# A change to a kernel

A Trainium2 kernel in raw Bass. Each change is traced through the code before it is run; then its result is given, and at the end why.

## The inputs

From the reference program:

~~~python
D_MODEL = 1024
BATCH = 1
SEQ = 512
DEPTH = 2
N_META = 16
CHUNK = 64
EPS = 1e-6
HG_HEADS = 4
HG_DIM = 128
HG_WIDTH = HG_HEADS * HG_DIM
RET_HEADS = 4
RET_DK = 32
RET_DV = 64
RET_QK_WIDTH = RET_HEADS * RET_DK
RET_V_WIDTH = RET_HEADS * RET_DV
ROPE_BASE = 10000.0
LRU_WIDTH = 256
LRU_BLOCKS = 4
LRU_BLOCK = LRU_WIDTH // LRU_BLOCKS
LRU_CONV = 4
LRU_C = 8.0
D_MIX = HG_WIDTH + RET_V_WIDTH + LRU_WIDTH
IN_SIZES = (HG_WIDTH, HG_WIDTH, HG_WIDTH, HG_WIDTH,
            RET_QK_WIDTH, RET_QK_WIDTH, RET_V_WIDTH, RET_V_WIDTH,
            LRU_WIDTH, LRU_WIDTH)
IN_COLS = sum(IN_SIZES)
IN_SPLITS = tuple(int(s) for s in np.cumsum(IN_SIZES)[:-1])
D_FF = 2816
FFN_CONV = 3
N_MIXERS = 2
N_ATTN_LAYERS = (DEPTH + 1) // 2
N_GMLP_LAYERS = DEPTH // 2
DIFF_HEADS = 8
DIFF_HEAD_DIM = D_MODEL // DIFF_HEADS // 2
DIFF_V_DIM = 2 * DIFF_HEAD_DIM
DIFF_QK_WIDTH = DIFF_HEADS * 2 * DIFF_HEAD_DIM
DIFF_V_WIDTH = DIFF_HEADS * DIFF_V_DIM
Q_BLOCK = 128
GMLP_GROUPS = 8
def setup_inputs(seed=0):
    out = dict(first_inputs(seed))
    for name, value in second_inputs(seed + 1).items():
        if name != "x":
            out[name + "_2"] = value
    return out
def setup_inputs(seed=0):
    import zlib
    import numpy as np
    out = dict(_drawn_inputs(seed))
    spreads = {}
    factors = {'lru_gate_a_b': 6.231, 'lru_gate_i_b': 4.59}
    for name, (base, spread) in spreads.items():
        noise = np.random.default_rng([zlib.crc32(name.encode()), seed]).standard_normal(out[name].shape)
        drawn = base * np.exp(spread * noise) if base else spread * noise
        out[name] = __import__('jax').numpy.asarray(drawn.astype(out[name].dtype))
    for name, factor in factors.items():
        out[name] = (out[name] * factor).astype(out[name].dtype)
    return out
~~~

## The kernel

This version passes the check below. Parts that the changes do not touch are left out, as marked.

~~~python
from contextlib import ExitStack
import numpy as np
import concourse.bass as bass
from concourse import mybir
F32 = mybir.dt.float32
F32R = mybir.dt.float32r
ALU = mybir.AluOpType
ACT = mybir.ActivationFunctionType
AX = mybir.AxisListType
ds = bass.ds
P = 128
D = 1024
KD = D // P
META, SEQ = 16, 512
T1 = META + SEQ
# ... lines 16 to 26 left out
HH, RH, RDK, RDV = 4, 4, 32, 64
AH, AD = 8, 64
LAM_INIT = 0.8 - 0.6
# ... lines 30 to 32 left out
MIX_TILES = 26
# ... lines 34 to 37 left out
TILE_RQ, TILE_RK, TILE_RV, TILE_LX, TILE_HF, TILE_HQ, TILE_HI, TILE_RG, TILE_LY, TILE_HG = \
    0, 1, 2, 4, 6, 10, 14, 18, 20, 22
TAPS = 4
# ... lines 41 to 60 left out
COL = {key: n for n, key in enumerate(ROWS)}
NROW_TILES = -(-len(ROWS) // P)
# ... lines 63 to 100 left out
    lg = np.log1p(-np.exp2(-5.0 - np.arange(RH)))
    tabs = []
    for sign, scale in ((1, 1.0), (-1, RDK ** -0.5)):
# ... lines 104 to 133 left out
    at, done = {}, 0
    for h, c in counts.items():
        at[h] = steps[done:done + c]
# ... lines 137 to 143 left out
SMALL_AT = (3, 16, 38)
# ... lines 145 to 148 left out
class Signal:
    def __init__(self, sem, events):
        self.sem = sem
        self.place = {e: n + 1 for n, e in enumerate(events)}
    def at(self, *event):
        return self.place[event]
# ... lines 155 to 160 left out
def build(nc, a, out, upto=99):
    ctx = ExitStack()
    with ctx:
        def sb(name, cols, dt=F32):
            return ctx.enter_context(nc.sbuf_tensor(name, [P, cols], dt))
        def sem(name):
            return ctx.enter_context(nc.semaphore(name))
        h = sb("h", KD * T1)
        xhigh = sb("xhigh", KD * T1, F32R)
        xlow = sb("xlow", KD * T1, F32R)
# ... lines 171 to 174 left out
        fresh = sb("fresh", 2 * T1)
        sqr = sb("sqr", 2 * T1)
        acc = sb("acc", T1)
        rstd = sb("rstd", T1)
        par = sb("par", NROW_TILES * P)
# ... lines 180 to 211 left out
        lamv = rg.sb("lamv", 4 * AD)
        rg = Region("mix")
        XP = T1 + TAPS - 1
        hg_gate = rg.sb("hg_gate", HH * T1)
# ... lines 216 to 219 left out
        ret_gate = rg.sb("ret_gate", 2 * T1)
        lru_gate_at = rg.at
        lru_gate = rg.sb("lru_gate", 2 * T1)
        logf_at = rg.at
        logf = rg.sb("logf", HH * T1)
        kk = rg.sb("kk", HH * T1)
        ro = rg.sb("ro", 2 * T1)
        lh = rg.sb("lh", 2 * T1)
        lr = rg.sb("lr", 2 * T1)
# ... lines 229 to 242 left out
        rv = rg.sb("rv", 2 * T1)
        lx = rg.sb("lx", 2 * XP)
        assert rg.at <= ret_gate_at
        rg = Region("mixr", ret_gate_at)
        rq = rg.sb("rq", T1)
        rk = rg.sb("rk", T1)
# ... lines 249 to 251 left out
        cv = rg.sb("cv", 2 * T1)
# ... lines 253 to 259 left out
        assert rg.at <= lev_at + (2 * 7 * 256 + 512) * 4
# ... lines 261 to 267 stand in the diff
        hidh = rg.sb("hidh", HF * T1, F32R)
# ... lines 269 to 281 left out
        at = rg.sb("at", 2 * T2)
# ... lines 283 to 298 left out
        GA = 11
# ... lines 300 to 313 left out
        big = ctx.enter_context(nc.psum_tensor("big", [P, 2048], F32))
        misc = ctx.enter_context(nc.psum_tensor("misc", [P, 2048], F32))
        BANK = 512
# ... lines 317 to 342 left out
        plan = []
# ... lines 344 to 372 left out
        plan = plan[:upto]
        used = [x for ph in plan for x in ph[2:] for x in (x if isinstance(x, list) else [x])]
        for ph in plan:
# ... lines 376 to 382 left out
        norm_of, tile_of, fill_of, unfresh, gain_of, x_of = {}, {}, {}, {}, {}, {}
        norms, tiles, fills, norm_T, wide_of = 0, 0, 0, [], {}
        for n, ph in enumerate(plan):
            T = T1 if n < 3 else TE if n == 3 else T2
            norm_of[n], tile_of[n] = norms, tiles
            fill_of[n] = fills
            if ph[0] == "final":
                continue
            wide_of[norms] = norms - sum(p[0] == "attn" for p in plan[:n])
# ... lines 392 to 402 stand in the diff
                gain_of[n], x_of[n] = ("mix_norm_2", 1), (xhigh, xlow)
            if ph[0] == "mix":
                tiles += MIX_TILES + 2 * KD
                fills += 4
            elif ph[0] == "attn":
# ... lines 408 to 415 left out
        for n, ph in enumerate(plan):
# ... lines 417 to 419 left out
        par_in, tab_in, gatew_in, lam_in, ws_in = [sem(n) for n in ("par_in", "tab_in", "gatew_in", "lam_in", "ws_in")]
        gate_zero, squares_in, par_in_soft = sem("gate_zero"), sem("squares_in"), sem("par_in_soft")
        x_turned, par_turned = sem("x_turned"), sem("par_turned")
        par_ready, small_step = sem("par_ready"), sem("small_step")
        small_act = sem("small_act")
# ... lines 425 to 428 left out
        slab_done, first_half = sem("slab_done"), sem("first_half")
        tile_out = [sem(f"tile_out{n}") for n in range(2)]
# ... lines 431 to 433 left out
        fresh_ready, xhigh_ready, x_ready = sem("fresh_ready"), sem("xhigh_ready"), sem("x_ready")
# ... lines 435 to 440 left out
        L2 = range(2)
        CH = range(len(CHUNKS))
        UN = range(len(UNITS))
        seq = [list(range(2, 2 + len(LEVELS[c > 0]))) + [0, 1] for c, _ in UNITS]
# ... lines 445 to 450 stand in the diff
        every_unit = [(l, u) for l in L2 for u in UN]
        inner_unit = [x for x in every_unit if UNITS[x[1]][0] < len(CHUNKS) - 1]
        every_chunk = [(l, c) for l in L2 for c in CH]
# ... lines 454 to 494 left out
        rgated = Signal(sem("rgated"), pairs)
        lgated = Signal(sem("lgated"), pairs)
        pad_zero = Signal(sem("pad_zero"), [(l,) for l in L2])
        cv_start = Signal(sem("cv_start"), pairs)
# ... lines 499 to 502 left out
        lru_step = Signal(sem("lru_step"), [(l, p, n) for l in L2 for part in (0, 1) for p in range(2)
                                            for n in (range(4) if part == 0 else range(4, 6))])
# ... lines 505 to 519 left out
        def hc(k, T=T1):
            return h[:, ds(k * T1 + (T1 - T), T)]
        def c1(t, k, n=T1, off=0):
            return t[:, ds(k * T1 + off, n)]
        def c2(t, k, n=T2, off=0):
            return t[:, ds(k * T2 + off, n)]
        def pcol(name, l, k=0):
            c = COL[(name, l, k)]
            return par[:, c:c + 1]
        def pdyn(name, l, k):
            return par[:, ds(COL[(name, l, 0)] + k, 1)]
        def wide(ps, slot, T):
            at0 = slot * 1024 + (BANK - parts(T)[0][1] if T > T2 else 0)
            return ps[:, at0:at0 + T]
# ... lines 534 to 538 left out
        S_LB, S_OML, S_OMLS, S_SP, S_NSP, S_GQ, S_SUB, S_NLAM, S_TMP, S_FG = 0, 8, 16, 24, 28, 32, 33, 34, 36, 56
        def sm(c, n=1):
            return small[:, c:c + n]
        def gain(n, k):
            if plan[n - 1][0] == "final":
                return small[:, ds(S_FG + k, 1)]
            return pdyn(*gain_of[n], k)
# ... lines 546 to 635 left out
        def _(eng):
# ... lines 637 to 643 left out
            def high_of(n):
                if n < n_slabs:
                    st = [s for s in stages if s.base <= n < s.base + s.slabs][0]
                    high_part(st, (n - st.base) % 2, (n - st.base) // 2)
# ... lines 648 to 658 left out
            def squares_of(j, k, s, T):
                eng.activation(c1(sqr, s, T), hc(k, T), ACT.Square).then_inc(squared, 1)
            def split_fresh(n, q, dst):
                eng.wait_ge(fresh_ready, q + 1 - unfresh[n])
                n = dst.shape[-1]
                eng.copy(dst, c1(fresh, q % 2, n)).then_inc(xhigh_ready, 1)
            SMALL_EXPS = ((S_TMP, S_TMP, 8), (S_TMP + 8, S_TMP + 8, 4), (S_TMP + 12, S_TMP + 12, 2))
            for k in range(KD):
                eng.wait_ge(h_loaded, k + 1)
# ... lines 668 to 674 stand in the diff
                    return
                T = norm_T[norm_of[m]]
                final = plan[m - 1][0] == "final"
                eng.wait_ge(tile_out[s], tiles_done)
                squares_free(norm_of[m], k)
# ... lines 680 to 702 left out
            def ffn(n, ph):
                T, drop = norm_T[norm_of[n]], norm_T[norm_of[n]] - kept(n)
                j0 = FFN_AT[n]
                for half in range(2):
# ... lines 707 to 709 left out
                    def body(i, ahead):
# ... lines 711 to 713 left out
                        if ph[0] == "cffn":
# ... lines 715 to 724 left out
                            eng.activation(zu[:, drop:T], wide(big, 1, T)[:, drop:T], ACT.Identity,
                                           bias=pdyn("ffn_conv_b", l, NF + f),
                                           scale=pdyn("ffn_conv_w", l, 2 * 2 * NF + NF + f)).then_inc(z_ready, 1)
# ... lines 728 to 745 left out
# ... lines 746 to 773 stand in the diff
                    b = bcum[:, 256 * (u % 2):256 * (u % 2) + nh * w]
                    g0 = steps.index((l, u, 2))
                    if part == 0:
# ... lines 777 to 782 left out
                    for p in range(0, CUT) if part == 0 else range(CUT, len(seq[u])):
# ... lines 784 to 791 left out
                        if j == 1:
                            for n in range(nh):
                                ins = eng.activation(e[:, n * w:(n + 1) * w], b[:, n * w:(n + 1) * w], ACT.Exp,
# ... lines 795 to 841 left out
                def out_high(c):
# ... lines 843 to 845 left out
                    eng.copy(by_chunk(oph, c), src).then_inc(oph_ready.sem, 1)
                def gate_sigmoid(p):
                    for x, (name, dst) in enumerate((("lru_gate_a_b", lr), ("lru_gate_i_b", li))):
                        eng.wait_ge(gated.sem, gated.at(l, p, "ai"[x]))
                        eng.activation(c1(dst, p), wide(misc, x, T1), ACT.Sigmoid, bias=pcol(name, l, p)
                                       ).then_inc(gsig.sem, 1)
                def ret_copy(c):
                    tk, w = CHUNKS[c]
                    at0 = 2 * BANK
# ... lines 855 to 896 stand in the diff
                for i in range(HH):
# ... lines 898 to 913 stand in the diff
                    eng.wait_ge(rgated.sem if j < 2 else lgated.sem, rgated.at(l, j) if j < 2 else lgated.at(l, j - 2))
                    eng.copy(c1(xhigh, 4 + j), c1(ro, j) if j < 2 else c1(lh, j - 2)).then_inc(xhigh_ready, 1)
# ... lines 916 to 931 stand in the diff
# ... lines 932 to 959 left out
            def attn(n, ph):
                first, outa, outb = ph[2], ph[3], ph[4]
                s0, t0, q0 = first.base, tile_of[n], fill_of[n]
                OB, VX = big[:, BANK:2 * BANK], big[:, 3 * BANK:4 * BANK]
                def leave(j):
                    x, m = ATT_TILES[j]
                    src = wide(big, j % 2, T2)
                    eng.wait_ge(slab_done, s0 + j + 1)
                    if x == 2:
                        if m >= 2:
                            eng.wait_ge(vturned, m - 1)
                        eng.copy(c2(vt, m % 2), src).then_inc(tile_out[j % 2], 1)
                        return
                    back = 2 if x else 3
                    if m >= back:
                        eng.wait_ge(ascored, 3 * (m - back + 1))
                    eng.copy(c2(kt, m % 2) if x else c2(qt, m % 3), src)
                    if m:
                        eng.wait_ge(qkms_done, m)
                    eng.activation(c1(sqr, x, T2), src, ACT.Square).then_inc(tile_out[j % 2], 1)
                def exps(i):
# ... lines 981 to 985 left out
                    for y, b in enumerate(bs):
                        L = (b + 1) * P
# ... lines 988 to 1114 left out
            for n, ph in enumerate(plan):
                if ph[0] == "mix":
                    mix(n, ph)
# ... lines 1118 to 1126 stand in the diff
            step = [0]
            def link(ins):
# ... lines 1129 to 1190 stand in the diff
                    eng.wait_ge(root_step, roots[0] * ROOT_STEPS)
                eng.memset(acc[:, 0:T], 0.0).then_inc(summed, 1)
            def add_squares(j, k, s, T):
                eng.wait_ge(squared, 8 * j + k + 1)
                eng.wait_ge(summed, 9 * j + 1 + k)
                eng.tensor_tensor(acc[:, 0:T], acc[:, 0:T], c1(sqr, s, T), ALU.add).then_inc(summed, 1)
            roots = [0]
            def root(dst, src, eps, done, tmp=acc, ahead=None):
# ... lines 1199 to 1201 left out
                def step(m, ins):
# ... lines 1203 to 1216 left out
            def give(q, write):
                if q >= 2:
                    eng.wait_ge(x_ready, q - 1)
                write(q % 2).then_inc(fresh_ready, 1)
            def split_low(q, high, low):
                eng.wait_ge(xhigh_ready, q + 1)
                n = high.shape[-1]
                eng.tensor_tensor(low, c1(fresh, q % 2, n), high.bitcast(F32), ALU.subtract).then_inc(x_ready, 1)
            def norm_root(j, T):
                eng.wait_ge(ms_done, j + 1)
                root(rcol[:, 0:len(blocks(T))], misc[:, 0:len(blocks(T))], EPS, rstd_ready, rcol2)
                eng.wait_ge(rstd_spread, wide_of[j] + 1)
                eng.tensor_copy(rstd[:, 0:T], by_block(misc, 0, T)).then_inc(rstd_wide, 1)
                eng.wait_ge(rstd_wide, wide_of[j] + 1)
            def low_of(n, k, T):
                xh, xl = x_of[n]
                eng.wait_ge(xhigh_ready, fill_of[n] + k + 1)
                eng.scalar_tensor_tensor(out=c1(xl, k, T), in0=hc(k, T), scalar=gain(n, k),
                                         in1=c1(xh, k, T).bitcast(F32), op0=ALU.mult, op1=ALU.subtract
                                         ).then_inc(x_ready, 1)
            def final_root(j):
                step = [0]
# ... lines 1239 to 1249 left out
                eng.tensor_tensor(rcol[:, 8:12], rcol[:, 0:4], rcol[:, 4:8], ALU.mult).then_inc(rstd_ready, 1)
# ... lines 1251 to 1267 stand in the diff
                eng.tensor_copy(hc(k), misc[:, (k % 2) * 1024 + 496:(k % 2) * 1024 + 1024]).then_inc(h_loaded, 1)
            for k in range(KD):
                add_squares(0, k, k % 2, T1)
            eng.wait_ge(par_turned, NROW_TILES)
# ... lines 1272 to 1277 stand in the diff
                halves_done(st, s, i)
                eng.tensor_tensor(hc(2 * i + s, T), wide(big, s, T), hc(2 * i + s, T), ALU.add
                                  ).then_inc(tile_out[s], 1)
# ... lines 1281 to 1325 left out
            def ffn(n, ph):
# ... lines 1327 to 1329 left out
                for half in range(2):
# ... lines 1331 to 1372 left out
                            eng.scalar_tensor_tensor(out=hc(k, T2), in0=hc(k, T2), scalar=pcol("final_norm_g", None, k),
                                                     in1=by_block(misc, 0, T2), op0=ALU.mult, op1=ALU.mult
                                                     ).then_inc(final_done, 1)
                        eng.wait_ge(final_done, KD)
                    repeat(eng, 1, HF, body)
                    residual(down, n, tile0 + 2 * HF, K, scale=None if conv else 0.5, last=half == 1)
            def mix(n, ph):
                l, first, outa, outb = ph[1], ph[2], ph[3], ph[4]
# ... lines 1381 to 1388 stand in the diff
                    b = bcum[:, 256 * (u % 2):256 * (u % 2) + len(heads) * w]
                    if u >= 2:
                        eng.wait_ge(exp_ready.sem, exp_ready.at(l, u - 2, 1))
                    for n, i in enumerate(heads):
                        ins = eng.tensor_tensor_scan(b[:, n * w:(n + 1) * w], one[:, 0:w],
                                                     logf[:, i * T1 + tk:i * T1 + tk + w], 0.0, ALU.mult, ALU.add)
                    ins.then_inc(scanned.sem, 1)
# ... lines 1396 to 1499 left out
                def rope(x):
# ... lines 1501 to 1508 left out
                    eng.tensor_tensor(t[:, :], t[:, :], rtmp[:, 0:T1], ALU.add).then_inc(rope_step.sem, 1)
                def conv(p):
                    eng.wait_ge(cv_start.sem, cv_start.at(l, p))
                    for m in range(TAPS - 1):
                        if m:
                            eng.wait_ge(cv_step.sem, cv_step.at(l, p, m - 1))
                        eng.scalar_tensor_tensor(out=c1(cv, p), in0=lx[:, p * XP + m:p * XP + m + T1],
# ... lines 1516 to 1522 stand in the diff
                def recurrence(p, part):
                    A, TH, I = c1(la, p), c1(lr, p), c1(li, p)
                    def chain(m, ins):
                        ins.then_inc(lru_step.sem, 1)
                        eng.wait_ge(lru_step.sem, lru_step.at(l, p, m))
# ... lines 1528 to 1557 left out
                def ret_carry(c):
# ... lines 1559 to 1561 left out
                        eng.tensor_copy(rstate[:, :], u).then_inc(rstate_ready.sem, 1)
# ... lines 1563 to 1609 stand in the diff
                    eng.tensor_tensor(c1(xlow, 4 + j), c1(ro, j) if j < 2 else c1(lh, j - 2),
                                      c1(xhigh, 4 + j).bitcast(F32), ALU.subtract).then_inc(x_ready, 1)
                for u in range(LAST):
                    select(u)
                    prep(u + 1, 1)
                    if u + 2 <= LAST:
# ... lines 1616 to 1621 stand in the diff
                        eng.wait_ge(gates_ready.sem, gates_ready.at(l, "ret"))
                        for p in range(2):
                            eng.wait_ge(rnormed.sem, rnormed.at(l, p))
                            eng.tensor_tensor(c1(ro, p), c1(ro, p), c1(ret_gate, p), ALU.mult).then_inc(rgated.sem, 1)
                        eng.wait_ge(gates_ready.sem, gates_ready.at(l, "lru"))
                        for p in range(2):
                            eng.tensor_tensor(c1(lh, p), c1(lh, p), c1(lru_gate, p), ALU.mult).then_inc(lgated.sem, 1)
# ... lines 1629 to 1648 left out
            def attn(n, ph):
                first, outa, outb = ph[2], ph[3], ph[4]
                s0, t0, q0 = first.base, tile_of[n], fill_of[n]
                SX, VX = 3 * BANK, big[:, 3 * BANK:4 * BANK]
# ... lines 1653 to 1762 left out
            def gmlp(n, ph):
# ... lines 1764 to 1852 left out
                for m in range(NG - 5, NG):
                    gate(m)
# ... lines 1855 to 1861 stand in the diff
                    continue
                if ph[0] in ("cffn", "ffn"):
                    if plan[n - 1][0] != "final":
                        norm_root(norm_of[n], norm_T[norm_of[n]])
                elif ph[0] == "attn":
                    pass
# ... lines 1868 to 1876 stand in the diff
            ident = square("identity")
            def slab(s, kc, xh, xl, T, slot, x0=0, width=T1, start=True, stop=True, before=None):
# ... lines 1879 to 1900 left out
            def first_pair(st, tile0, T, q0, width=T1, X=None, n=None, spread=True):
                xh, xl = X or (xhigh, xlow)
                for step in range(KD + LAG):
                    if step in (0, LAG):
                        slab_ready(st.base + step // LAG)
                        slot_free(step // LAG, tile0 // 2)
                    if n is not None and step == MEANS_AT:
                        norm_means(n)
                    if n is not None and spread and step == SPREAD_AT:
                        norm_spread(n)
                    if step < KD:
                        eng.wait_ge(x_ready, q0 + step + 1)
                    for s, k in ((0, step), (1, step - LAG)):
                        if not 0 <= k < KD:
                            continue
                        for y, (w, x) in enumerate(((whigh, xh), (whigh, xl), (wlow, xh))):
                            for c, cn in parts(T):
                                mm = eng.matmul(wide(big, s, T)[:, c:c + cn],
                                                w[:, (s * KC + k) * P:(s * KC + k + 1) * P],
                                                x[:, k * width + c:k * width + c + cn],
                                                start=k == 0 and y == 0, stop=k == KD - 1 and y == 2)
                        if k == KD - 1:
                            mm.then_inc(slab_done, 1)
# ... lines 1924 to 1940 left out
            def norm_means(n):
                j = norm_of[n]
                T = norm_T[j]
                eng.wait_ge(summed, 9 * (j + 1))
                mm = column_means(misc, 0, "mean1024", acc, T)
                if plan[n - 1][0] == "final":
                    eng.wait_ge(summed2, 9)
                    mm = column_means(misc, 4, "mean1024", acc2, T)
                mm.then_inc(ms_done, 1)
            def norm_spread(n):
                j = norm_of[n]
                T = norm_T[j]
                eng.wait_ge(rstd_ready, wide_of[j] + 1)
                mm = row_spread(misc, 0, 0, T)
                if plan[n - 1][0] == "final":
                    mm = row_spread(misc, 1, 8, T)
                mm.then_inc(rstd_spread, 1)
# ... lines 1958 to 2016 left out
            def mix(n, ph):
                l, first, outa, outb = ph[1], ph[2], ph[3], ph[4]
                s0, t0, q0 = first.base, tile_of[n], fill_of[n]
                def tile_wait(i):
                    eng.wait_ge(tile_out[i % 2], (t0 + i) // 2 + 1)
                def tile(i):
                    slab_ready(s0 + i)
                    slot_free(i % 2, (t0 + i) // 2)
                    slab(i % 2, KD, xhigh, xlow, T1, i % 2)
# ... lines 2026 to 2155 left out
                def ret_apply(c):
# ... lines 2157 to 2171 left out
                    if c < len(CHUNKS) - 1:
# ... lines 2173 to 2179 stand in the diff
# ... lines 2180 to 2257 left out
            def attn(n, ph):
                first, outa, outb = ph[2], ph[3], ph[4]
                s0, t0, q0 = first.base, tile_of[n], fill_of[n]
                SX, OB, VX = 3 * BANK, big[:, BANK:2 * BANK], big[:, 3 * BANK:4 * BANK]
# ... lines 2262 to 2287 left out
                def tile_wait(j):
                    eng.wait_ge(tile_out[j % 2], (t0 + j) // 2 + 1)
# ... lines 2290 to 2390 left out
            def gmlp(n, ph):
# ... lines 2392 to 2461 left out
                            out_steps(s, half, range(8 * half, 8 * half + 8))
# ... lines 2463 to 2471 stand in the diff
    from concourse.bass_utils import run_bass_kernel_spmd
# ... lines 2473 to 2481 left out
~~~

## The check

Each version is built for the chip and then run in the instruction-level simulator with its race detector on. The run must end, and the outputs must be finite and agree with the reference within bounds. A version can fail by a data race, a semaphore race, a deadlock, NaN or inf, wrong values, a read of memory that it has not written, or a refusal by the build. The simulator fills memory that was never written with NaN and refuses most reads of bytes that still belong to an earlier tile.

## Change 1, to the kernel above

~~~diff
--- before.py
+++ after.py
@@ -261,7 +261,7 @@
         rg = Region("mixo", logf_at)
         oph = rg.sb("oph", HH * T1, F32R)
         opl = rg.sb("opl", HH * T1, F32R)
-        rtmp, rsqr, htok = acc, sqr, (acc, rstd)
+        rtmp, rsqr, htok = acc, sqr, (acc, lr)
         rg = Region("ffn")
         x2h = rg.sb("x2h", KD * T1, F32R)
         x2l = rg.sb("x2l", KD * T1, F32R)
@@ -392,11 +392,14 @@
             norms += 1
             norm_T.append(T)
             fills += KD
-            unfresh[n] = (KD * sum(p[0] in ("cffn", "ffn") for p in plan[:n]) + 4 * sum(p[0] == "mix" for p in plan[:n])
+            unfresh[n] = (KD * sum(p[0] in ("cffn", "ffn") for p in plan[:n])
+                          + (KD + 4) * sum(p[0] == "mix" for p in plan[:n])
                           + KD * sum(p[0] in ("attn", "gmlp") for p in plan[:n + 1]))
             if ph[0] in ("cffn", "ffn"):
                 gain_of[n] = ("norm_ffn_g", ph[1]) if ph[0] == "cffn" else (f"ffn{ph[1] % 2 + 1}_norm_2", ph[1] // 2)
                 x_of[n] = (x2h, x2l) if plan[n - 1][0] in ("mix", "attn", "gmlp") else (xhigh, xlow)
+            if ph[0] == "mix":
+                gain_of[n], x_of[n] = ("norm_mix_g", ph[1]), (xhigh, xlow)
             if ph[0] == "attn":
                 gain_of[n], x_of[n] = ("mix_norm_2", 0), (xhigh, xlow)
             if ph[0] == "gmlp":
@@ -445,6 +448,8 @@
         steps = [(l, u, j) for l in L2 for u in UN for j in seq[u]]
         fk_ready = Signal(sem("fk_ready"), [(l, i) for l in L2 for i in range(HH)])
         logf_ready = Signal(sem("logf_ready"), [(l,) for l in L2])
+        hf_ready = Signal(sem("hf_ready"), [(l, i) for l in L2 for i in range(HH)])
+        hq_ready = Signal(sem("hq_ready"), [(l, i) for l in L2 for i in range(HH)])
         decay_ready = Signal(sem("decay_ready"), [x for x in steps if x[2] >= 2])
         exp_ready = Signal(sem("exp_ready"), steps)
         lev_ready = Signal(sem("lev_ready"), steps)
@@ -668,7 +673,11 @@
                 squares_free(0, k)
                 squares_of(0, k, k % 2, T1)
             high_of(0)
-            high_of(1)
+            eng.wait_ge(par_ready, NROW_TILES)
+            for k in range(KD):
+                if k == KD // 2:
+                    high_of(1)
+                eng.activation(c1(xhigh, k), hc(k), ACT.Identity, scale=gain(0, k)).then_inc(xhigh_ready, 1)
             def after_residual(n, k, s, tiles_done):
                 m = next_of(n)
                 if m is None:
@@ -746,28 +755,22 @@
             def mix(n, ph):
                 l, first, outa, outb = ph[1], ph[2], ph[3], ph[4]
                 s0, t0, q0 = first.base, tile_of[n], fill_of[n]
-                def begin(i):
+                def ahead(i):
                     high_of(s0 + i + 2)
-                    eng.wait_ge(slab_done, s0 + i + 1)
-                def leave(ins, i):
-                    ins.then_inc(tile_out[i % 2], 1)
-                def tile(i):
-                    begin(i)
-                    src = wide(big, i % 2, T1)
-                    if TILE_HF <= i < TILE_HQ:
-                        f = i - TILE_HF
-                        eng.activation(c1(logf, f), src, ACT.Sigmoid)
-                        leave(eng.activation(c1(kk, f), src, ACT.Sigmoid, scale=-1.0), i)
-                    elif TILE_HQ <= i < TILE_HI:
-                        leave(eng.activation(c1(q, i - TILE_HQ), src, ACT.Silu), i)
-                    elif i in (TILE_LX, TILE_LX + 1):
-                        c = i - TILE_LX
-                        leave(eng.copy(lx[:, c * XP + TAPS - 1:(c + 1) * XP], src), i)
-                    else:
-                        for lo, t, m in ((TILE_HI, v, 4), (TILE_RQ, rq, 1), (TILE_RK, rk, 1), (TILE_RV, rv, 2),
-                                         (TILE_HG, hg_gate, 4), (TILE_RG, ret_gate, 2), (TILE_LY, lru_gate, 2)):
-                            if lo <= i < lo + m:
-                                leave(eng.copy(c1(t, i - lo), src), i)
+                def tile_wait(i):
+                    eng.wait_ge(tile_out[i % 2], (t0 + i) // 2 + 1)
+                def forget_sigmoids(i):
+                    tile_wait(TILE_HF + i)
+                    eng.activation(c1(logf, i), c1(kk, i), ACT.Sigmoid)
+                    eng.activation(c1(kk, i), c1(kk, i), ACT.Sigmoid, scale=-1.0).then_inc(hf_ready.sem, 1)
+                def query_silu(i):
+                    tile_wait(TILE_HQ + i)
+                    eng.activation(c1(q, i), c1(q, i), ACT.Silu).then_inc(hq_ready.sem, 1)
+                def conv_start(p):
+                    tile_wait(TILE_LX + p)
+                    eng.activation(c1(cv, p), lx[:, p * XP + TAPS - 1:(p + 1) * XP], ACT.Identity,
+                                   bias=pcol("lru_conv_b", l, p), scale=pcol("lru_conv_w", l, 2 * (TAPS - 1) + p)
+                                   ).then_inc(cv_start.sem, 1)
                 def exps(u, part):
                     c, heads = UNITS[u]
                     w, nh = CHUNKS[c][1], len(heads)
@@ -855,42 +858,42 @@
                     eng.wait_ge(rapplied.sem, rapplied.at(l, c))
                     eng.copy(ro[:, :].rearrange("p (i t) -> p i t", i=2)[:, :, tk:tk + w],
                              misc[:, at0:at0 + 2 * P].rearrange("p (i t) -> p i t", i=2)[:, :, 0:w]).then_inc(ro_ready.sem, 1)
-                def tile_wait(i):
-                    eng.wait_ge(tile_out[i % 2], (t0 + i) // 2 + 1)
-                for k in range(KD):
-                    split_fresh(n, q0 + k, c1(xhigh, k))
                 for i in range(6):
                     if i == 5:
                         eng.wait_ge(rvturned.sem, rvturned.at(l))
                         eng.copy(rvtok[0:META, 0:256], misc[0:META, 0:256])
                         eng.copy(rvtok[:, 256:1280], misc[:, 256:1280]).then_inc(rvtok_ready.sem, 1)
-                    tile(i)
+                        conv_start(0)
+                    ahead(i)
                     if n == 0 and i < len(SMALL_EXPS):
                         src, dst, cols = SMALL_EXPS[i]
                         eng.wait_ge(small_step, SMALL_AT[i])
                         eng.activation(sm(dst, cols), sm(src, cols), ACT.Exp).then_inc(small_act, 1)
-                for p in range(2):
-                    tile_wait(TILE_LX + p)
-                    eng.activation(c1(cv, p), lx[:, p * XP + TAPS - 1:(p + 1) * XP], ACT.Identity,
-                                   bias=pcol("lru_conv_b", l, p), scale=pcol("lru_conv_w", l, 2 * (TAPS - 1) + p)
-                                   ).then_inc(cv_start.sem, 1)
+                conv_start(1)
                 eng.wait_ge(rkturned.sem, rkturned.at(l))
                 eng.copy(rktok[0:META, 0:P], misc[0:META, 1280:1280 + P])
                 eng.copy(rktok[:, P:5 * P], misc[:, 1280 + P:1280 + 5 * P]).then_inc(rktok_ready.sem, 1)
-                tile(6)
+                ahead(6)
+                forget_sigmoids(0)
                 gate_sigmoid(0)
-                tile(7)
+                ahead(7)
+                forget_sigmoids(1)
                 gate_sigmoid(1)
-                tile(8)
-                tile(9)
+                ahead(8)
+                forget_sigmoids(2)
+                ahead(9)
+                forget_sigmoids(3)
                 for p in range(2):
                     eng.wait_ge(gsig.sem, gsig.at(l, 1, "i"))
                     eng.activation(c1(la, p), c1(lr, p), ACT.Exp, scale=sm(S_NSP + 2 * l + p))
                     eng.activation(c1(lr, p), c1(lr, p), ACT.Tanh, scale=sm(S_SP + 2 * l + p)).then_inc(lru_exp.sem, 1)
                 ret_copy(0)
                 for i in range(10, 14):
-                    tile(i)
+                    ahead(i)
+                    if i > 10:
+                        query_silu(i - 11)
                     ret_copy(i - 9)
+                query_silu(3)
                 for p in range(2):
                     eng.wait_ge(lru_step.sem, lru_step.at(l, p, 3))
                     eng.activation(c1(lr, p), c1(lr, p), ACT.Sqrt).then_inc(lru_root.sem, 1)
@@ -898,16 +901,16 @@
                     eng.wait_ge(fk_ready.sem, fk_ready.at(l, i))
                     ins = eng.activation(c1(logf, i), c1(logf, i), ACT.Ln, bias=sm(S_LB + 4 * l + i))
                 ins.then_inc(logf_ready.sem, 1)
-                tile(14)
+                ahead(14)
                 for p in range(2):
                     eng.wait_ge(rcentred.sem, rcentred.at(l, p))
                     eng.activation(c1(rsqr, p), c1(ro, p), ACT.Square).then_inc(rsq.sem, 1)
-                tile(15)
                 exps(0, 0)
                 exps(0, 1)
-                tile(16)
+                ahead(15)
+                ahead(16)
                 exps(1, 0)
-                tile(17)
+                ahead(17)
                 tokens(0)
                 exps(1, 1)
                 def operand_high(j):
@@ -916,16 +919,14 @@
                 for u in range(LAST):
                     if u + 2 <= LAST:
                         exps(u + 2, 0)
-                    if u == 2:
-                        eng.wait_ge(lru_step.sem, lru_step.at(l, 1, 5))
                     if u < LAST - 1:
-                        tile(18 + u)
+                        ahead(18 + u)
                     else:
-                        eng.wait_ge(slab_done, s0 + MIX_TILES)
-                        leave(eng.copy(c1(hg_gate, HH - 1), wide(big, 1, T1)), MIX_TILES - 1)
                         for j in range(4):
                             operand_high(j)
                         high_of(s0 + MIX_TILES + 1)
+                    if u == 1:
+                        eng.wait_ge(lru_step.sem, lru_step.at(l, 1, 5))
                     out_copy(u)
                     tokens(u + 1)
                     if u == LAST - 1:
@@ -1118,9 +1119,6 @@
                     continue
                 if ph[0] == "final":
                     continue
-                T = norm_T[norm_of[n]]
-                for k in range(KD if n not in x_of else 0):
-                    split_fresh(n, fill_of[n] + k, c1(xhigh, k, T))
                 {"cffn": ffn, "ffn": ffn, "attn": attn, "gmlp": gmlp}[ph[0]](n, ph)
         @block.vector
         def _(eng):
@@ -1129,62 +1127,66 @@
                 step[0] += 1
                 ins.then_inc(small_step, 1)
                 eng.wait_ge(small_step, step[0])
-            def small_parameters():
+            def small_parameters(part):
                 lg = [par[:, COL[("hg_lb_logits", l, 0)]:COL[("hg_lb_logits", l, 0)] + 4] for l in L2]
                 tmp = sm(S_TMP, 8)
                 mx = sm(S_TMP + 8, 4)
-                link(eng.tensor_tensor(mx, lg[0], lg[1], ALU.max))
-                link(eng.tensor_tensor(sm(S_TMP, 4), lg[0], mx, ALU.subtract))
-                link(eng.tensor_tensor(sm(S_TMP + 4, 4), lg[1], mx, ALU.subtract))
-                assert step[0] == SMALL_AT[0]
-                eng.wait_ge(small_act, 1)
-                link(eng.tensor_tensor(mx, sm(S_TMP, 4), sm(S_TMP + 4, 4), ALU.add))
-                link(eng.reciprocal(mx, mx))
-                link(eng.tensor_tensor(sm(S_TMP, 4), sm(S_TMP, 4), mx, ALU.mult))
-                link(eng.tensor_tensor(sm(S_TMP + 4, 4), sm(S_TMP + 4, 4), mx, ALU.mult))
-                link(eng.tensor_tensor(sm(S_TMP + 4, 4), sm(S_TMP, 4), sm(S_TMP + 4, 4), ALU.add))
-                link(eng.tensor_tensor(sm(S_LB, 4), sm(S_TMP, 4), sm(S_TMP, 4), ALU.subtract))
-                link(eng.tensor_tensor(sm(S_LB + 4, 4), sm(S_TMP + 4, 4), sm(S_TMP, 4), ALU.subtract))
-                link(eng.tensor_scalar(sm(S_OML, 8), sm(S_LB, 8), -1.0, 1.0, ALU.mult, ALU.add))
-                link(eng.tensor_scalar(sm(S_OMLS, 8), sm(S_OML, 8), float(P) ** -0.5, None, ALU.mult))
                 lam = small[:, S_TMP + 16:S_TMP + 20]
                 y = sm(S_TMP + 8, 4)
                 z = sm(S_TMP, 4)
                 z2 = sm(S_TMP + 4, 4)
-                for l in L2:
-                    c = COL[("lru_lambda", l, 0)]
-                    link(eng.tensor_copy(lam[:, 2 * l:2 * l + 2], par[:, c:c + 2]))
-                link(eng.tensor_scalar(z, lam, -1.0, None, ALU.mult))
-                link(eng.tensor_tensor(y, z, lam, ALU.min))
-                assert step[0] == SMALL_AT[1], step[0]
-                eng.wait_ge(small_act, 2)
-                link(eng.tensor_scalar(sm(S_SP, 4), z, 0.0, None, ALU.max))
-                link(eng.tensor_scalar(z, y, 2.0, None, ALU.add))
-                link(eng.reciprocal(z, z))
-                link(eng.tensor_tensor(z, z, y, ALU.mult))
-                link(eng.tensor_tensor(z2, z, z, ALU.mult))
-                terms = [1.0 / k for k in range(15, 1, -2)]
-                link(eng.tensor_scalar(y, z2, terms[0], None, ALU.mult))
-                for t in terms[1:]:
-                    link(eng.scalar_tensor_tensor(out=y, in0=y, scalar=t, in1=z2, op0=ALU.add, op1=ALU.mult))
-                link(eng.scalar_tensor_tensor(out=y, in0=y, scalar=1.0, in1=z, op0=ALU.add, op1=ALU.mult))
-                link(eng.scalar_tensor_tensor(out=y, in0=y, scalar=2.0, in1=sm(S_SP, 4), op0=ALU.mult, op1=ALU.add))
-                link(eng.tensor_scalar(sm(S_SP, 4), y, 8.0, None, ALU.mult))
-                link(eng.tensor_scalar(sm(S_NSP, 4), y, -8.0, None, ALU.mult))
-                link(eng.scalar_tensor_tensor(out=sm(S_GQ), in0=pcol("attn_q_norm_2", 0), scalar=AD ** -0.5,
-                                              in1=pcol("attn_k_norm_2", 0), op0=ALU.mult, op1=ALU.mult))
-                link(eng.tensor_scalar(sm(S_SUB), pcol("attn_subln_2", 0), 1.0 - LAM_INIT, None, ALU.mult))
-                eng.wait_ge(lam_in, 64)
-                for k in range(2):
-                    x0, x1 = (lamv[:, (2 * k + i) * AD:(2 * k + i + 1) * AD] for i in range(2))
-                    link(eng.tensor_tensor(x0, x0, x1, ALU.mult))
-                    link(eng.tensor_reduce(sm(S_TMP + 12 + k), x0, AX.X, ALU.add))
-                assert step[0] == SMALL_AT[2], step[0]
-                eng.wait_ge(small_act, 3)
-                fg, f1 = (par[:, COL[key]:COL[key] + KD] for key in (("final_norm_g", None, 0), ("ffn1_norm_2", 0, 0)))
-                link(eng.tensor_tensor(sm(S_FG, KD), fg, f1, ALU.mult))
-                link(eng.tensor_tensor(sm(S_NLAM), sm(S_TMP + 13), sm(S_TMP + 12), ALU.subtract))
-                link(eng.tensor_scalar(sm(S_NLAM), sm(S_NLAM), LAM_INIT, None, ALU.subtract))
+                if part == 0:
+                    link(eng.tensor_tensor(mx, lg[0], lg[1], ALU.max))
+                    link(eng.tensor_tensor(sm(S_TMP, 4), lg[0], mx, ALU.subtract))
+                    link(eng.tensor_tensor(sm(S_TMP + 4, 4), lg[1], mx, ALU.subtract))
+                    assert step[0] == SMALL_AT[0]
+                if part == 1:
+                    eng.wait_ge(small_act, 1)
+                    link(eng.tensor_tensor(mx, sm(S_TMP, 4), sm(S_TMP + 4, 4), ALU.add))
+                    link(eng.reciprocal(mx, mx))
+                    link(eng.tensor_tensor(sm(S_TMP, 4), sm(S_TMP, 4), mx, ALU.mult))
+                    link(eng.tensor_tensor(sm(S_TMP + 4, 4), sm(S_TMP + 4, 4), mx, ALU.mult))
+                    link(eng.tensor_tensor(sm(S_TMP + 4, 4), sm(S_TMP, 4), sm(S_TMP + 4, 4), ALU.add))
+                    link(eng.tensor_tensor(sm(S_LB, 4), sm(S_TMP, 4), sm(S_TMP, 4), ALU.subtract))
+                    link(eng.tensor_tensor(sm(S_LB + 4, 4), sm(S_TMP + 4, 4), sm(S_TMP, 4), ALU.subtract))
+                    link(eng.tensor_scalar(sm(S_OML, 8), sm(S_LB, 8), -1.0, 1.0, ALU.mult, ALU.add))
+                    link(eng.tensor_scalar(sm(S_OMLS, 8), sm(S_OML, 8), float(P) ** -0.5, None, ALU.mult))
+                    for l in L2:
+                        c = COL[("lru_lambda", l, 0)]
+                        link(eng.tensor_copy(lam[:, 2 * l:2 * l + 2], par[:, c:c + 2]))
+                    link(eng.tensor_scalar(z, lam, -1.0, None, ALU.mult))
+                    link(eng.tensor_tensor(y, z, lam, ALU.min))
+                    assert step[0] == SMALL_AT[1], step[0]
+                if part == 2:
+                    eng.wait_ge(small_act, 2)
+                    link(eng.tensor_scalar(sm(S_SP, 4), z, 0.0, None, ALU.max))
+                    link(eng.tensor_scalar(z, y, 2.0, None, ALU.add))
+                    link(eng.reciprocal(z, z))
+                    link(eng.tensor_tensor(z, z, y, ALU.mult))
+                    link(eng.tensor_tensor(z2, z, z, ALU.mult))
+                    terms = [1.0 / k for k in range(15, 1, -2)]
+                    link(eng.tensor_scalar(y, z2, terms[0], None, ALU.mult))
+                    for t in terms[1:]:
+                        link(eng.scalar_tensor_tensor(out=y, in0=y, scalar=t, in1=z2, op0=ALU.add, op1=ALU.mult))
+                    link(eng.scalar_tensor_tensor(out=y, in0=y, scalar=1.0, in1=z, op0=ALU.add, op1=ALU.mult))
+                    link(eng.scalar_tensor_tensor(out=y, in0=y, scalar=2.0, in1=sm(S_SP, 4), op0=ALU.mult, op1=ALU.add))
+                    link(eng.tensor_scalar(sm(S_SP, 4), y, 8.0, None, ALU.mult))
+                    link(eng.tensor_scalar(sm(S_NSP, 4), y, -8.0, None, ALU.mult))
+                    link(eng.scalar_tensor_tensor(out=sm(S_GQ), in0=pcol("attn_q_norm_2", 0), scalar=AD ** -0.5,
+                                                  in1=pcol("attn_k_norm_2", 0), op0=ALU.mult, op1=ALU.mult))
+                    link(eng.tensor_scalar(sm(S_SUB), pcol("attn_subln_2", 0), 1.0 - LAM_INIT, None, ALU.mult))
+                    eng.wait_ge(lam_in, 64)
+                    for k in range(2):
+                        x0, x1 = (lamv[:, (2 * k + i) * AD:(2 * k + i + 1) * AD] for i in range(2))
+                        link(eng.tensor_tensor(x0, x0, x1, ALU.mult))
+                        link(eng.tensor_reduce(sm(S_TMP + 12 + k), x0, AX.X, ALU.add))
+                    assert step[0] == SMALL_AT[2], step[0]
+                if part == 3:
+                    eng.wait_ge(small_act, 3)
+                    fg, f1 = (par[:, COL[key]:COL[key] + KD] for key in (("final_norm_g", None, 0), ("ffn1_norm_2", 0, 0)))
+                    link(eng.tensor_tensor(sm(S_FG, KD), fg, f1, ALU.mult))
+                    link(eng.tensor_tensor(sm(S_NLAM), sm(S_TMP + 13), sm(S_TMP + 12), ALU.subtract))
+                    link(eng.tensor_scalar(sm(S_NLAM), sm(S_NLAM), LAM_INIT, None, ALU.subtract))
             def clear_sum(j, T):
                 if j:
                     eng.wait_ge(ms_done, j)
@@ -1251,17 +1253,6 @@
                 eng.wait_ge(rstd_spread, wide_of[j] + 1)
                 eng.tensor_copy(rstd[:, 0:T2], by_block(misc, 1, T2)).then_inc(rstd_wide, 1)
                 eng.wait_ge(rstd_wide, wide_of[j] + 1)
-            def norm(n, name, l):
-                j, q0 = norm_of[n], fill_of[n]
-                T = norm_T[j]
-                norm_root(j, T)
-                for k in range(KD + 1):
-                    if k < KD:
-                        give(q0 + k, lambda s: eng.scalar_tensor_tensor(
-                            out=c1(fresh, s, T), in0=hc(k, T), scalar=pcol(name, l, k), in1=rstd[:, 0:T],
-                            op0=ALU.mult, op1=ALU.mult))
-                    if k:
-                        split_low(q0 + k - 1, c1(xhigh, k - 1, T), c1(xlow, k - 1, T))
             clear_sum(0, T1)
             for k in range(KD):
                 eng.wait_ge(x_turned, k + 1)
@@ -1272,6 +1263,8 @@
             for n in range(NROW_TILES):
                 eng.tensor_copy(par[:, n * P:(n + 1) * P], misc[:, n * P:(n + 1) * P]).then_inc(par_ready, 1)
             eng.wait_ge(par_ready, NROW_TILES)
+            for k in range(KD):
+                low_of(0, k, T1)
             def halves_done(st, s, i):
                 eng.wait_ge(slab_done if s else first_half, (st.base if s else st.half) + i + 1)
             def partial_tile(st, T, i, s):
@@ -1381,8 +1374,19 @@
                 s0, t0, q0 = first.base, tile_of[n], fill_of[n]
                 def tile_wait(i):
                     eng.wait_ge(tile_out[i % 2], (t0 + i) // 2 + 1)
-                eng.memset(lx[:, :].rearrange("p (c t) -> p c t", c=2)[:, :, 0:TAPS - 1], 0.0).then_inc(pad_zero.sem, 1)
                 one = square("one")
+                def scale(i):
+                    eng.wait_ge(slab_done, s0 + i + 1)
+                    dst = None
+                    for lo, t, m in ((TILE_RQ, rq, 1), (TILE_RK, rk, 1), (TILE_RV, rv, 2), (TILE_HF, kk, 4),
+                                     (TILE_HQ, q, 4), (TILE_HI, v, 4), (TILE_RG, ret_gate, 2),
+                                     (TILE_LY, lru_gate, 2), (TILE_HG, hg_gate, 4)):
+                        if lo <= i < lo + m:
+                            dst = c1(t, i - lo)
+                    if dst is None:
+                        c = i - TILE_LX
+                        dst = lx[:, c * XP + TAPS - 1:(c + 1) * XP]
+                    eng.tensor_tensor(dst, wide(big, i % 2, T1), rstd[:, 0:T1], ALU.mult).then_inc(tile_out[i % 2], 1)
                 def scan(u):
                     c, heads = UNITS[u]
                     tk, w = CHUNKS[c]
@@ -1516,7 +1520,7 @@
                                                  scalar=pcol("lru_conv_w", l, 2 * m + p), in1=c1(cv, p),
                                                  op0=ALU.mult, op1=ALU.add).then_inc(cv_step.sem, 1)
                 def forget(i):
-                    tile_wait(TILE_HF + i)
+                    eng.wait_ge(hf_ready.sem, hf_ready.at(l, i))
                     eng.tensor_scalar(c1(logf, i), c1(logf, i), sm(S_OML + 4 * l + i), F_MIN, ALU.mult, ALU.max)
                     eng.tensor_scalar(c1(kk, i), c1(kk, i), sm(S_OMLS + 4 * l + i), None, ALU.mult
                                       ).then_inc(fk_ready.sem, 1)
@@ -1563,47 +1567,66 @@
                     else:
                         eng.wait_ge(rstate_ready.sem, rstate_ready.at(l, c - 1))
                         eng.tensor_tensor(rstate[:, :], u, rstate[:, :], ALU.add).then_inc(rstate_ready.sem, 1)
+                for i in range(4):
+                    if n == 0:
+                        small_parameters(i)
+                    scale(i)
+                eng.memset(lx[:, :].rearrange("p (c t) -> p c t", c=2)[:, :, 0:TAPS - 1], 0.0).then_inc(pad_zero.sem, 1)
                 rope(0)
                 rope(1)
                 ret_query(0)
+                scale(4)
                 conv(0)
+                scale(5)
                 conv(1)
-                for i in range(3):
-                    forget(i)
+                scale(6)
+                scale(7)
+                forget(0)
+                scale(8)
+                forget(1)
                 ret_mask(0)
                 ret_query(1)
-                forget(3)
+                scale(9)
+                forget(2)
                 ret_carry(0)
                 ret_mask(1)
                 ret_query(2)
+                forget(3)
                 recurrence(0, 0)
+                scale(10)
                 ret_carry(1)
                 ret_mask(2)
                 ret_query(3)
                 recurrence(1, 0)
+                scale(11)
                 ret_carry(2)
                 ret_mask(3)
                 ret_query(4)
+                scale(12)
                 ret_carry(3)
                 ret_mask(4)
+                scale(13)
                 for p in range(2):
                     recurrence(p, 1)
+                scale(14)
                 for p in range(2):
                     eng.wait_ge(rmean.sem, rmean.at(l, p))
                     eng.tensor_tensor(c1(ro, p), c1(ro, p), wide(misc, p, T1), ALU.subtract).then_inc(rcentred.sem, 1)
                 eng.wait_ge(logf_ready.sem, logf_ready.at(l))
-                for i in range(HH):
-                    tile_wait(TILE_HQ + i)
+                eng.wait_ge(hq_ready.sem, hq_ready.at(l, HH - 1))
                 prep(0, 0)
                 prep(0, 1)
                 eng.wait_ge(rvar.sem, rvar.at(l))
                 root(rcol[:, 0:20], misc[:, 0:20], EPS, rrstd.sem, rcol2)
+                scale(15)
                 prep(1, 0)
                 for p in range(2):
                     eng.wait_ge(rspread.sem, rspread.at(l, p))
                     eng.scalar_tensor_tensor(out=c1(ro, p), in0=c1(ro, p), scalar=pcol("ret_norm_g", l),
                                              in1=by_block(misc, p, T1), op0=ALU.mult, op1=ALU.mult
                                              ).then_inc(rnormed.sem, 1)
+                scale(16)
+                scale(17)
                 qo, ta, To = q0 + KD, t0 + MIX_TILES, T1 if l == 0 else TE
                 def operand_low(j):
                     eng.wait_ge(xhigh_ready, qo + j + 1)
@@ -1616,6 +1639,7 @@
                         prep(u + 2, 0)
                     if UNITS[u][0] < len(CHUNKS) - 1:
                         carry(u)
+                    scale(18 + u)
                     if u % 2 == 0:
                         out_root(u // 2)
                     if u == 6:
@@ -1855,7 +1879,6 @@
                     low(m - 1)
                 low(NG - 1)
                 residual(sa, n, t0 + 2 * NG, T2, bias=lambda k: pdyn("gmlp_b_out_2", 0, k), per_tile=2, late=1)
-            names = {"mix": "norm_mix_g", "cffn": "norm_ffn_g"}
             for n, ph in enumerate(plan):
                 if ph[0] == "final":
                     final_root(norm_of[n])
@@ -1868,9 +1891,7 @@
                 elif ph[0] == "gmlp":
                     norm_root(norm_of[n], norm_T[norm_of[n]])
                 else:
-                    norm(n, names[ph[0]], ph[1])
-                if n == 0:
-                    small_parameters()
+                    norm_root(norm_of[n], norm_T[norm_of[n]])
                 {"mix": mix, "cffn": ffn, "ffn": ffn, "attn": attn, "gmlp": gmlp}[ph[0]](n, ph)
         @block.tensor
         def _(eng):
@@ -2173,7 +2194,7 @@
                         mm = eng.matmul(misc[:, 3 * BANK:3 * BANK + 256], rktok[0:w, c * P:(c + 1) * P],
                                         rvtok[0:w, c * 256:(c + 1) * 256], start=True, stop=True)
                     mm.then_inc(rapplied.sem, 1)
-                first_pair(first, t0, T1, q0)
+                first_pair(first, t0, T1, q0, n=n)
                 tile(2)
                 tile(3)
                 rotate()
@@ -2463,9 +2484,6 @@
                 repeat(eng, 0, KD // 2 - 1, two)
             for n, ph in enumerate(plan):
                 if ph[0] != "final":
-                    if n not in x_of:
-                        norm_means(n)
-                        norm_spread(n)
                     {"mix": mix, "cffn": ffn, "ffn": ffn, "attn": attn, "gmlp": gmlp}[ph[0]](n, ph)
 def kernel(upto=99, **inputs):
     import concourse.bacc as bacc
~~~

### Trace

1. The hunks in order.
- `htok` becomes `(acc, lr)`.
- `unfresh` counts `KD + 4` per earlier mix; mix gains `gain_of` and `x_of = (xhigh, xlow)`.
- New signals `hf_ready`, `hq_ready`.
- ACT prologue writes `xhigh` from `h` times gain; `high_of(1)` moves to k = 4.
- ACT mix: PSUM copies go; `ahead`, `forget_sigmoids`, `query_silu`, `conv_start` come; the `lru_step` wait moves from u = 2 to u = 1.
- `small_parameters` is cut into four parts.
- DVE: `norm` removed, `low_of(0, ...)` added, `scale(i)` writes every mix tile from `big` times `rstd`.
- PE: `first_pair(..., n=n)`; the separate means and spread go.

2. Algebra. The norm is h·g·rstd, with rstd one value per token column. The matmul contracts over channels, so rstd moves out to the output columns. `scale` multiplies `wide(big, i % 2, T1)` by `rstd[:, 0:T1]`, before any sigmoid, Silu or convolution. Tiles 0, 1, 2-3, 6-9, 10-13, 14-17, 18-19, 20-21 and 22-25 match the list; 4 and 5 fall to `lx`. All 26 are covered: 0 to 17 explicitly, then `scale(18 + u)`. `operand_high` is issued beside tile 25, so the loop ends at u = 7 and LAST is 8. One PSUM input and one SBUF input is legal on VectorE.

3. Startup. Could `gain(0, k)` pick `small` because `plan[n - 1]` is `plan[-1]`? The old `norm_means(0)` made the same test and would then have waited on `summed2`; moreover a trailing "final" would have no norm for `final_root`. So it picks `pdyn`. ACT waits `par_ready` before reading `par`, and it waited `h_loaded` for each k. DVE's `low_of` waits `xhigh_ready` at k+1. PE waits `x_ready` at step+1. `high_of(1)` sits after only four `xhigh` writes, which depend on nothing from slab 1. This closes.

4. Fresh counts. A mix used to pass 8 of its 12 fills through `fresh`; now none. `(KD + 4)` for earlier mixes subtracts 12. The mix calls to `split_fresh` are removed, so its own unfresh value does not matter. `x_ready` still rises by 8 through `low_of`. For n = 2 the high and low parts come from the preceding residual; the branch in `after_residual` is left out, as is the DVE one. The phase before, `cffn` after a mix, reads `x2h, x2l`, so `xhigh` is free to be filled while it runs.

5. Norm handshake. `norm_root` waits `ms_done` j+1, then `rstd_spread`, copies to `rstd` and waits `rstd_wide`. PE posts both inside `first_pair`. Does PE block on DVE before posting? Tiles 0 and 1 use the two free slots, and DVE's `low_of(0, ...)` precedes `norm_root`. The means read `acc` after `summed` 9; `rope` reuses `acc` only after `ms_done`. PE's later rotation into `misc` needs `rq`, which `scale(0)` writes after `rstd_wide`. No cycle and no early overwrite appears.

6. Life of `rstd`. It is now read until tile 25. The old `htok[1]` would have overwritten it; `lr` replaces it. Is `lr` dead by then? The recurrence reads it as `TH`, and its last step is `lru_step` (l,1,5). With 9 units, chunk 0 is unit 0 and chunk 1 is units 1 and 2, in line with `out_root(u // 2)` at even u. If the left-out `out_copy` alternates by chunk or by unit, the first write of `htok[1]` is at u = 1, and ACT waits (l,1,5) just before `out_copy(1)`. `lr` is 2·T1 columns, enough for a T1 tile. `mixo` covers logf and kk, 8·T1 columns, which ends before `ro` and so before `lr`.

7. The old u = 2 wait stood before tile 20 and `lru_gate`. Does its move expose that region? The writer is now DVE, and `chain` makes DVE wait on its own recurrence steps. PE readers are older than slab 20 and 18, whose `slab_done` is waited. `cv_start` was waited by DVE too. This closes.

8. Forget path. `scale(6)` writes `kk[0]` and posts the fourth increment of `tile_out[0]` when t0 = 0; ACT waits 6 // 2 + 1 = 4. ACT writes logf, then kk in place, and posts `hf_ready`; ScalarE is strict FIFO by the Trainium skill's PSUM page. `forget(i)` waits `hf_ready`. Queries: `query_silu` 0 to 3 after tiles 10 to 13; DVE waits `hq_ready` (l, 3). ACT reads `q` only after `tile_wait`. The last tile 25 posts `tile_out[1]` from DVE, the same engine that posts the residual increments, so producers are fewer than before.

9. Pad. The memset of `lx` pads comes after `scale(3)`. `conv(0)` reads them after `cv_start`, which ACT posts after tile 4, and `scale(4)` is later on DVE than the memset. VectorE too is strict FIFO by the same page. This closes.

10. Small parameters. Part 0 ends at 3 links. Part 1 adds 9, two copies and two more: 16, equal to `SMALL_AT[1]`. Part 2 adds 1+4+1+6+4+2+4 = 22: 38. ACT posts exponential 1 after `ahead(0)`, which at most needs slab 0 done; DVE has not to run `scale(0)` for that. Exponential 2 follows slab 1, and 3 follows slab 2, whose slot `scale(0)` freed. Part 2 reads `lamv` before `scale(2)`, where previously ACT wrote tiles 0 and 1 before it as well. No cycle.

11. Middle order, the deadlock question. `scale(8)` precedes `forget(1)`, so tile 10 has its slot. `forget(1)` needs ACT past `gate_sigmoid(0)`, fed by `conv(0)`, already issued. `scale(9)` follows `ret_mask(0)`; PE must score chunk 0 before tile 11. That PE order is left out. `scale(10)` follows `recurrence(0, 0)`, whose exponentials come after tile 9's sigmoids on ACT and need no later tile. `query_silu(0)` stands after `ahead(11)`, needing tile 11, freed by `scale(9)`. `query_silu(1)` needs `scale(11)`, after `ret_mask(2)`; ACT has issued `ret_copy(1)` by then. `query_silu(3)` needs `scale(13)`, after `ret_mask(4)`; ACT has issued `ret_copy(4)`. Square roots follow, then `recurrence(p, 1)`. No cycle among printed lines.

12. Late order. `exps(0, *)` now precede `ahead(15)`. They need `prep(0, *)`, which needs `logf_ready` and `hq_ready`, both earlier on ACT. Slab 16 is fed by `ahead(14)`. `exps(1, 0)` needs `prep(1, 0)`, after `scale(15)`: tile 15 needs `scale(13)` only. `scale(15)` follows `rvar`; PE must not put tile 17 before it, an order left out. In the loop `ahead(18 + u)` needs tile 18+u, freed by `scale(16 + u)`, one trip or more back. The gate activations on ACT are left out; they now read what DVE writes, so they need `tile_wait`, a name both versions define there.

13. Weighing. The riskiest access is ACT's write into `lr` as `htok[1]`, closed by the `lru_step` (l,1,5) wait at u = 1. The remaining doubt is the left-out PE order against the later `scale` calls, with the gate reads second. The printed lines show no fault, and the forecast is a pass.

Verdict before the run: it passes the check (chance of passing: 75 in 100).

### Result

The version failed with a data race.

~~~text
RaceCondition: Single-core race (core 0)
WRITE(xhigh) without proper synchronization with prior op READ(xhigh) which is PE instruction #1670, but this WRITE is only synchronized with PE instructions through #1641.
Prior Instruction I-13129 :  PE Matmult out=[dt.float32@big_set+1272:[[2048, 128], [1, 264]]] in=[dt.float32r@xhigh_set+2112:[[4224, 128], [1, 264]], dt.float32r@wlow_set+1920:[[2816, 128], [1, 128]]] start_tensor_calc=False stop_tensor_calc=False tile_size=(128, 128) tile_position=(0, 0) 
Current Instruction I-2934 : ACT TensorCopy wait:S[rgated]>=1 out=[dt.float32r@xhigh_set+2112:[[4224, 128], [1, 528]]] in=[dt.float32@mix_ro_62_set:[[1056, 128], [1, 528]]]  update:S[xhigh_ready]++1
~~~

## Trying a fix

ACT's write at `xhigh+2112` is column 4·528, thus `operand_high(0)`: it has waited `rgated` and overwrites chunk 4. The PE read #1670 takes chunk 4 with `wlow+1920`, block 15 = 1·11 + 4 (2816 columns are two slots of 11 blocks), and writes `big+1272`, slot 1. A tile has 8·3·2 = 48 matmuls, and chunk 4's first `wlow` matmul is number 4·6 + 5 = 29. 1641 + 29 = 1670, so ACT is likely ordered after tile 24 only, and the reader is in tile 25. The change removed `eng.wait_ge(slab_done, s0 + MIX_TILES)` together with the `hg_gate` copy. That wait also protected `xhigh`; `rgated` says nothing of tile 25. A repair must order all four operand writes after slab 25. Restoring the wait before the `operand_high` loop does this, and `xhigh_ready` carries the order to `operand_low`'s `xlow` writes.

~~~diff
--- before.py
+++ after.py
@@ -923,4 +923,5 @@
                         ahead(18 + u)
                     else:
+                        eng.wait_ge(slab_done, s0 + MIX_TILES)
                         for j in range(4):
                             operand_high(j)
~~~

`slab_done` at `s0 + MIX_TILES` comes with tile 25's last matmul, after every read of `xhigh` and `xlow` by the mix tiles. No count changes. The old kernel held the same wait at the same place; tile 25's slot now comes from `scale(23)` on DVE one trip or more earlier, so a deadlock is unlikely. The left-out gate reads, the `lr` reuse and the second mix could still hide a fault, which leaves moderate doubt. Chance of passing: 78 in 100.

The patched version passed the check.

The run confirms that the restored wait closes the race and that no deadlock follows; the patched version was not run on a chip. It is a cure: tile 25's reads now end before `xhigh` is overwritten. ACT gives up starting those copies beside tile 25, and holds back `high_of(s0 + MIX_TILES + 1)` behind them, as before the change. The wait could also stand inside `operand_high`. That the #1670 reader is in tile 25 rested partly on the left-out order of `slab`.

## Why change 1 failed

The deciding rule is in the message: a write must be synchronized with the earlier read. Before the change the `slab_done` wait in the last trip's `else` gave that order. Afterwards VectorE issues `scale(24)` before the u == 6 gate products that raise `rgated`, so that signal reaches no further. A chip could be harmed too: the Trainium skill's architecture page says engines run in parallel and synchronize only through semaphores.

The trace in hindsight. No step visited `operand_high`'s write. Step 2 used `operand_high` only to infer LAST = 8. Step 1 recorded "PSUM copies go" without listing the waits that left with them. Step 12 followed the loop through `ahead(18 + u)`, then turned to the gate activations and never took up the last trip's `else`, where the deleted wait stands above four writes into `xhigh`. The unchecked assumption was that the wait served only the `hg_gate` copy.

The printed code shows otherwise. `slab(i % 2, KD, xhigh, xlow, T1, i % 2)` in `tile(i)` is handed `xhigh` with all `KD` blocks, and `scale(18 + u)` reaches tile 25 only at u = 7, after the u == 6 gates.

Step 13 consequently ranked the wrong access as riskiest: the `lr` write named there is not the one reported, and the patched version passes with that write unchanged. Its sentence that the printed lines show no fault was false too, since the deleted wait and the four writes below it are printed.

To carry over. When a copy moves to another engine and its wait is deleted, list every later access on the old engine that the wait also ordered, and find for each the wait that now orders it after the accesses it conflicts with.
